# A change to a kernel

A Trainium2 kernel in raw Bass. Each change is traced through the code before it is run; then its result is given, and at the end why.

## The inputs

From the reference program:

~~~python
D_MODEL = 1024
BATCH = 1
SEQ = 256
DEPTH = 2
GRID_W = 64
CTX_LEN = 256
LN_EPS = 1e-5
HEAD_DIM = 64
N_HEADS_A = D_MODEL // (2 * HEAD_DIM)
V_DIM = 2 * HEAD_DIM
QK_W = N_HEADS_A * 2 * HEAD_DIM
V_W = N_HEADS_A * V_DIM
ATTN_OUT = V_W
ATTN_SCALE = HEAD_DIM ** -0.5
Q_BLOCK = 128
ROPE_BASE = 10000.0
ROPE_AXIS_PAIRS = HEAD_DIM // 4
CHUNK = 128
SGU_GROUPS = 4
SGU_W = D_MODEL // 2
SGU_GC = SGU_W // SGU_GROUPS
AB_IN = 2 * QK_W + V_W + 2 * SGU_W
AB_OUT = ATTN_OUT + SGU_W
AB_SPLITS = [QK_W, 2 * QK_W, 2 * QK_W + V_W, 2 * QK_W + V_W + SGU_W]
POOL_WINDOWS = (2, 4, 8, 16)
N_POOL_GROUPS = len(POOL_WINDOWS)
POOL_W = D_MODEL
POOL_GC = POOL_W // N_POOL_GROUPS
P_HEADS = 8
N_KEYS = 128
N_EXPERTS = N_KEYS * N_KEYS
P_TOPK = 16
D_KEY = 256
D_KEY_HALF = D_KEY // 2
PEER_BLOCK = 128
N_MIXERS = 2
N_MOBA = (DEPTH + 1) // 2
N_GDN = DEPTH // 2
MOBA_HEAD_DIM = 128
MOBA_HEADS = D_MODEL // MOBA_HEAD_DIM
MOBA_WIDTH = MOBA_HEADS * MOBA_HEAD_DIM
MOBA_BLOCK = 256
def setup_inputs(seed=0):
    out = dict(first_inputs(seed))
    for name, value in second_inputs(seed + 1).items():
        if name != "x":
            out[name + "_2"] = value
    return out
def setup_inputs(seed=0):
    import zlib
    import numpy as np
    out = dict(_drawn_inputs(seed))
    spreads = {}
    factors = {'ada_b': 2.736,
     'diff_lam': 5.426,
     'diff_norm_g': 7.489,
     'sgu_ln_g': 8.0,
     'sgu_ln_b': 29.767,
     'sgu_b': 7.094,
     'pool_scale': 4.979,
     'ln_g_2': 11.692,
     'ln_b_2': 12.06,
     'gdn_norm_w_2': 49.764}
    for name, (base, spread) in spreads.items():
        noise = np.random.default_rng([zlib.crc32(name.encode()), seed]).standard_normal(out[name].shape)
        drawn = base * np.exp(spread * noise) if base else spread * noise
        out[name] = __import__('jax').numpy.asarray(drawn.astype(out[name].dtype))
    for name, factor in factors.items():
        out[name] = (out[name] * factor).astype(out[name].dtype)
    return out
~~~

## The kernel

This version passes the check below. Parts that the changes do not touch are left out, as marked.

~~~python
import math
import numpy as np
import concourse.bass as bass
from concourse import mybir
F = mybir.dt.float32
U32 = mybir.dt.uint32
ALU = mybir.AluOpType
ACT = mybir.ActivationFunctionType
AX = mybir.AxisListType.X
NEG = -1e30
ALPHA = 4.0 ** 0.25
F16 = mybir.dt.float16
R = mybir.dt.float32r
# ... lines 14 to 74 left out
    at, out = 0, {}
# ... lines 76 to 106 left out
    def up(self):
        self.n += 1
        return self.sem
    def at(self, k):
        assert k > 0
        return self.sem, self.base + k
    def now(self):
        return self.sem, self.n
class Signals(dict):
# ... lines 116 to 122 left out
    def of(self, *names):
        return [self[x] for x in names]
    def here(self, *names):
        for x in names:
            if x not in self:
                self.passing.add(x)
        return [self[x] for x in names]
# ... lines 130 to 135 left out
def build(nc, w, cst_d, prm_d, rows_d, cnd_d, x_d, xT_d, cT_d, sguw_d, lng_d, out_d):
    pe, dve, act, pool, sp = nc.tensor, nc.vector, nc.scalar, nc.gpsimd, nc.sync
    sg = Signals(nc)
# ... lines 139 to 156 left out
    PS = nc.alloc_psum_tensor("PS", [128, 8, 512], F)
# ... lines 158 to 165 left out
        at, n = CONST_AT[name]
        return CP[:, at:at + n]
    ident, ones, iota, iota16 = cp("ident"), cp("ones"), cp("iota"), cp("iota16")
    def prm(name):
        at, n = PRM_AT[name]
        return PR[:, at:at + n]
    def row(name):
        at, n = ROW_AT[name]
# ... lines 174 to 189 left out
    def slot_of(kind, i):
        s = ITEM[kind, i] % RING
        return ring[:, s * 2048:(s + 1) * 2048]
    def loaded(kind, i):
        n = ITEM[kind, i]
        return full[n % RING], 16 * (n // RING + 1)
    def read_of(kind, i):
        return was_read[ITEM[kind, i] % RING]
    def read_done(kind, i):
        n = ITEM[kind, i]
        return was_read[n % RING], n // RING + 1
    def sp_ring():
        for n, (kind, i) in enumerate(STREAM):
            s = n % RING
            src = w[kind][i]
            if n >= RING:
                sp.wait_ge(was_read[s], n // RING)
            sp.dma_start(ring[:, s * 2048:s * 2048 + src.shape[1]], src).then_inc(full[s], 16)
# ... lines 208 to 227 left out
    def projT3(hi, lo, b, HH, HL, out, ready=lambda c: None):
        h3, l3 = (z.rearrange("p (c f) -> p c f", c=8) for z in (hi, lo))
        sl = slice(b * 128, (b + 1) * 128)
        for c in range(8):
            ready(c)
            t = mm3(out, (h3[:, c, sl], l3[:, c, sl]), (HH[:, c, :], HL[:, c, :]), c == 0, c == 7)
        return t
    def projR3(hi, lo, tb, HH, HL, out, ready=lambda c: None):
        h3, l3 = (z.rearrange("p (c f) -> p c f", c=8) for z in (hi, lo))
        sl = slice(tb * 128, (tb + 1) * 128)
# ... lines 238 to 241 left out
    def transpose4(bank, src, k0=0):
        for j in range(4):
            t = pe.transpose(PS[:, bank, j * 128:(j + 1) * 128], src(j), ident)
        return t
    def dve_ada(kind, n, cond, cols):
        wt = slot_of(kind, n)
        dve.wait_ge(*loaded(kind, n))
# ... lines 249 to 252 left out
        t.then_inc(read_of(kind, n), 1)
    def dve_ada_end(kind, n, cols, bias, scales):
        dve.wait_ge(*read_done(kind, n))
# ... lines 256 to 259 left out
    def dve_gate(cols, work):
        diagonal, = sg.of("gate_diagonal")
        dve.tensor_tensor(work.rearrange("p (c m) -> p c m", c=8), ident.unsqueeze(1).to_broadcast([128, 8, 128]),
                          cols.unsqueeze(2).to_broadcast([128, 8, 128]), ALU.mult).then_inc(diagonal.up(), 1)
    def pe_gate(work, banks):
        diagonal, sums = sg.of("gate_diagonal", "gate_sums")
# ... lines 266 to 268 left out
    def act_gate(banks):
        sums, gate = sg.of("gate_sums", "gate")
# ... lines 271 to 273 left out
    def pool_ln(i):
        ln, moved = sg.of("ln_loaded", "ln_done")
        if i:
            pool.wait_ge(*moved.now())
        for j in range(2):
            src = lng_d[2 * i + j:2 * i + j + 1, :].rearrange("a d -> (a d)").partition_broadcast(128)
            pool.dma_start(LN[:, 1024 * j:1024 * j + 1024], src).then_inc(ln.sem, 16)
# ... lines 281 to 283 left out
    def dve_ln(i, y_of, order=TILES, gated=None, mod=None):
        st, mv, rs, nm = ln_parts()
        gate, var, sd, nrm, moved = sg.of("gate", "ln_var", "ln_sd", "ln_shift", "ln_done")
# ... lines 287 to 294 left out
        dve.wait_ge(*(gated or gate.at(1)))
# ... lines 296 to 302 left out
        for k, (tb, nh) in enumerate(order):
            sl = slice(nh * 512, nh * 512 + 512)
            dve.wait_ge(*y_of(k))
            dve.tensor_tensor(tmp[:, tb, sl], PS[:, YB[tb][nh], :], GR[:, sl], ALU.mult).then_inc(d.up(), 1)
            dve.wait_ge(*d.now())
            dve.scalar_tensor_tensor(xs[:, tb, sl], xs[:, tb, sl], ALPHA, tmp[:, tb, sl],
# ... lines 309 to 315 left out
            dve.bn_stats(st[:, o:o + 6], xs[:, tb, sl]).then_inc(d.up(), 1)
# ... lines 317 to 325 left out
    def dve_ln_gain(i, after):
        ln, moved = sg.of("ln_loaded", "ln_done")
        dve.wait_ge(ln.sem, 32 * (i + 1))
        for tb in range(2):
# ... lines 330 to 335 left out
    def act_ln():
        st, mv, rs, nm = ln_parts()
        var, sd, nrm, scale = sg.of("ln_var", "ln_sd", "ln_shift", "ln_scaled")
# ... lines 339 to 349 left out
    def pe_turn():
        scale, turned, part = sg.of("ln_scaled", "x_turned", "turned_part")
        for tb in range(2):
            pe.wait_ge(*scale.at(tb + 1))
            for c in range(8):
                at = c % 2 * 256 + tb * 128
                t = pe.transpose(PS[:, 4 + c // 2, at:at + 128], xs[:, tb, c * 128:(c + 1) * 128], ident)
# ... lines 357 to 361 left out
    def act_hT(i, HH):
        sc, sh = FM[:, 0:8], FM[:, 8:16]
        h_dve, h_hi = sg.of("h_dve", "h_hi")
# ... lines 365 to 371 left out
        def high(q, *ready):
            act.wait_ge(*ready)
            act.copy(HH[:, 2 * q:2 * q + 2, :], hT[:, 2 * q:2 * q + 2, :]).then_inc(h_hi.up(), 1)
        one = scaled(1)
        high(0, *h_dve.at(1))
        high(1, *one)
        three = scaled(3)
        high(2, *h_dve.at(2))
        high(3, *three)
    def dve_hT(i, HH, HL):
        sc, sh = FM[:, 0:8], FM[:, 8:16]
        h_dve, h_hi, h_lo = sg.of("h_dve", "h_hi", "h_lo")
# ... lines 384 to 389 left out
        for q in range(4):
            dve.wait_ge(*h_hi.at(q + 1))
            c = slice(2 * q, 2 * q + 2)
            dve.tensor_tensor(HL[:, c, :], hT[:, c, :], HH[:, c, :].bitcast(F), ALU.subtract).then_inc(h_lo.up(), 1)
# ... lines 394 to 396 left out
    class Parts:
# ... lines 398 to 400 left out
        def of(self, m):
            return self.slots[m % self.n]
    NEXT = ["wq0", "pin", "wq1", "min", "gin"]
    def act_next(i, b, *slot_free):
        split, = sg.of("split")
        act.wait_ge(*loaded(NEXT[i], b))
        act.wait_ge(*slot_free)
        act.copy(HI[:, 2048 * b:2048 * b + 2048], slot_of(NEXT[i], b)).then_inc(split.up(), 1)
    def dve_next(i, b):
        split, = sg.of("split")
        dve.wait_ge(split.sem, 2 * i + b + 1)
        dve.tensor_tensor(LO[:, 2048 * b:2048 * b + 2048], slot_of(NEXT[i], b), HI[:, 2048 * b:2048 * b + 2048].bitcast(F),
                          ALU.subtract).then_inc(read_of(NEXT[i], b), 1)
    def act_hi(parts, kind, i, m, *slot_free):
        hi, = sg.of("hi")
        act.wait_ge(*loaded(kind, i))
        if m >= parts.n:
            act.wait_ge(*slot_free)
        act.copy(parts.of(m)[0], slot_of(kind, i)).then_inc(hi.up(), 1)
    def dve_lo(parts, kind, i, m):
        hi, = sg.of("hi")
        h, l = parts.of(m)
        dve.wait_ge(*hi.at(m + 1 - parts.first))
        dve.tensor_tensor(l, slot_of(kind, i), h.bitcast(F), ALU.subtract).then_inc(read_of(kind, i), 1)
    def pool_lo(parts, kind, i, m):
        hi, = sg.of("hi")
# ... lines 427 to 433 stand in the diff
            hi, lo = parts.of(m0 + n)
# ... lines 435 to 440 stand in the diff
                sl = slice(tb * 128, (tb + 1) * 128)
                o = PS[:, YB[tb][nh], :]
                for c in range(4):
                    kc = kg * 4 + c
                    t = mm3(o, (HH[:, kc, sl], HL[:, kc, sl]), (h3[:, c, :], l3[:, c, :]), kc == 0, kc == 7)
                if kg:
                    t.then_inc(y.up(), 1)
                elif tb:
                    t.then_inc(group.up(), 1)
    def rows3_end(n, groups):
        y, group = sg.of("y_done", "group")
        return y.at(n + 1) if n % 2 else group.at(groups + n // 2 + 1)
    condT = prm("cond").rearrange("p (c z) -> p c z", z=2)
    ar = Arena()
    qT = ar.get("qT", 2048, "p (h t) -> p h t", h=8)
# ... lines 456 to 485 left out
    def pe_start():
        silu, mod_rows, rows_in, mod_cols = sg.here("silu", "mod_rows", "rows_in", "mod_cols")
        def turn(q):
            pe.wait_ge(*rows_in.at(q + 1))
            for o in range(4 * q, 4 * q + 4):
                t = pe.transpose(PS[:, 4, 2 * o:2 * o + 2], rows2[:, 128 * o:128 * o + 128], ident[0:2, 0:2])
            t.then_inc(mod_cols.up(), 1)
        pe.wait_ge(*silu.at(1))
        for n in range(8):
            wt = slot_of("adn", n).rearrange("p (c f) -> p c f", c=8)
            pe.wait_ge(*loaded("adn", n))
            for c in range(8):
                t = mm(PS[0:2, n // 2, n % 2 * 256:n % 2 * 256 + 256], condT[:, c, :], wt[:, c, :], c == 0, c == 7)
            t.then_inc(read_of("adn", n), 1)
# ... lines 500 to 504 left out
    def act_start():
        silu, x_in, x_hi, rows_in = sg.here("silu", "x_in", "x_hi", "rows_in")
        act.wait_ge(fetched["prm"], 16)
        act.activation(prm("cond"), prm("cond"), ACT.Silu).then_inc(silu.up(), 1)
        act.wait_ge(fetched["c"], 16)
        act.activation(CR[:, :], CR[:, :], ACT.Silu).then_inc(silu.up(), 1)
        for q in range(4):
            act.wait_ge(*read_done("adn", 2 * q + 1))
# ... lines 513 to 521 left out
    def dve_start():
# ... lines 523 to 525 left out
        both = PS[:, 4, 0:32].rearrange("p (o z) -> p z o", z=2)
# ... lines 527 to 538 left out
        for q in range(2):
            dve.wait_ge(*x_hi.at(q + 1))
            c = slice(4 * q, 4 * q + 4)
            dve.tensor_tensor(XL[:, c, :], hT[:, c, :], XH[:, c, :].bitcast(F), ALU.subtract).then_inc(x_lo.up(), 1)
    def dve_context():
# ... lines 544 to 549 left out
        dve.tensor_tensor(YL, hcT, YH.bitcast(F), ALU.subtract).then_inc(x_lo.up(), 1)
# ... lines 551 to 566 left out
    def dve_unit_norm():
        lam_sum, evac, var = sg.here("lam_sum", "evac", "unit_var")
# ... lines 569 to 575 left out
        dve.wait_ge(*evac.at(8))
        for tb in range(2):
# ... lines 578 to 588 left out
    def dve_unit_v():
# ... lines 590 to 592 left out
        dve.tensor_tensor(lam[:, 2:3], lam[:, 0:1], lam[:, 1:2], ALU.subtract).then_inc(d.up(), 1)
# ... lines 594 to 599 left out
        for tb in range(2):
            dve.tensor_scalar(gv[:, tb, :], gv[:, tb, :], mv[:, 2 * tb:2 * tb + 1], rs[:, tb:tb + 1],
                              ALU.subtract, ALU.mult).then_inc(d.up(), 1)
# ... lines 603 to 606 left out
    def pe_unit_mix():
        v, mixed = sg.here("unit_v", "unit_mixed")
        pe.wait_ge(fetched["sguw"], 16)
        for tb in range(2):
            pe.wait_ge(*v.at(tb + 1))
            for g4 in range(4):
                sl = slice(g4 * 128, (g4 + 1) * 128)
                t = mm(PS[:, 6 + tb, sl], sguw[:, g4, :], gv[:, tb, sl], True, True)
            t.then_inc(mixed.up(), 1)
    def dve_unit_gate():
        mixed, u = sg.here("unit_mixed", "unit_gated")
        for tb in range(2):
            dve.wait_ge(*mixed.at(tb + 1))
            for g4 in range(4):
                sl = slice(g4 * 128, (g4 + 1) * 128)
                t = dve.scalar_tensor_tensor(gu[:, tb, sl], PS[:, 6 + tb, sl], prm("sgub")[:, g4:g4 + 1],
# ... lines 623 to 626 left out
        for tb in range(2):
# ... lines 628 to 631 left out
        for tb in range(2):
# ... lines 633 to 635 left out
    def dve_unit_lo():
        u_hi, = sg.here("unit_hi")
        for tb in range(2):
            sl = slice(tb * 128, (tb + 1) * 128)
            dve.wait_ge(*u_hi.at(tb + 1))
            dve.tensor_tensor(UL[:, :, sl], PS[:, 6 + tb, :].rearrange("p (g q) -> p g q", g=4),
                              UH[:, :, sl].bitcast(F), ALU.subtract).then_inc(d.up(), 1)
    def pe_ab():
        x_lo, group, evac, rot, sin = sg.here("x_lo", "group", "evac", "rotated", "rope_sin")
        def rotate(r):
            i = AB_OF_ROPE[r]
            pe.wait_ge(*evac.at(i + 1))
# ... lines 648 to 650 left out
        for m, n in enumerate(AB_ORDER):
            hi, lo = ab.of(m)
            pe.wait_ge(*read_done("abin", n))
# ... lines 654 to 657 left out
            for i, z, b, r in ab_of(n):
                H, L = (XH, XL) if z == "x" else (YH, YL)
                if i >= 6:
                    was = AB_GROUPS[i - 6][3]
                    pe.wait_ge(*(evac.at(i - 5) if was is None else sin.at(was + 1)))
# ... lines 663 to 671 left out
    def act_ab():
        group, evac, rot, cos = sg.here("group", "evac", "rotated", "rope_cos")
        def hi(m):
            act_hi(ab, "abin", AB_ORDER[m], m, *(group.at(AB_ENDS[m - 2]) if m >= 2 else ()))
        for m, n in enumerate(AB_ORDER):
# ... lines 677 to 680 left out
            for i, z, b, r in ab_of(n):
                act.wait_ge(*group.at(i + 1))
                src = PS[:, i % 6, 0:256]
                at = n % 4 * 256
                if r is not None:
# ... lines 686 to 688 left out
                    act.copy(raws[r % 2], src).then_inc(evac.up(), 1)
                elif n < 8:
                    act.copy(kT[:, (2 * n + b) % 8, 0:256], src).then_inc(evac.up(), 1)
                elif n < 12:
                    act.copy(va[:, (2 if z == "x" else 0) + b, at:at + 256], src).then_inc(evac.up(), 1)
                else:
                    act.activation(gg[:, b, at:at + 256], src, ACT.Gelu_apprx_tanh).then_inc(evac.up(), 1)
# ... lines 696 to 699 left out
    def dve_ab():
        evac, rot, cos, sin, add = sg.here("evac", "rotated", "rope_cos", "rope_sin", "rope_add")
        def rotate(r):
            i = AB_OF_ROPE[r]
            dst, tm = rope_dst(r), tms[r % 2]
            dve.wait_ge(*evac.at(i + 1))
# ... lines 706 to 766 left out
    UNITS = [(h, qb) for h in range(8) for qb in range(2)]
    NU = len(UNITS)
    def about_hi(m):
        n, (out_hi,) = ABOUT_ORDER[m], sg.here("out_hi")
        act.wait_ge(*loaded("about", n))
        if m >= 2:
            act.wait_ge(*about_end(m - 2))
        act.copy(bo.of(m)[0], slot_of("about", n)).then_inc(out_hi.up(), 1)
    def about_lo(m):
        n, (out_hi,) = ABOUT_ORDER[m], sg.here("out_hi")
        dve.wait_ge(*out_hi.at(m + 1))
        dve.tensor_tensor(bo.of(m)[1], slot_of("about", n), bo.of(m)[0].bitcast(F), ALU.subtract).then_inc(
# ... lines 779 to 782 left out
    def pe_attention():
        s_, e_, comb, tr, at_, o_, oc = sg.here(
            "scores", "exps", "combined", "p_turned", "p_kept", "o_done", "o_kept")
        for step in range(NU + 3):
            u = step
            if u < NU:
                h, qb = UNITS[u]
                for m in range(2):
                    i = 2 * u + m
                    if i >= 4:
                        pe.wait_ge(*e_.at(i - 3))
# ... lines 794 to 796 left out
            if 0 <= u < NU:
# ... lines 798 to 800 left out
                transpose4(4 + u % 2, lambda j: pA[u % 2][:, j * 128:(j + 1) * 128]).then_inc(tr.up(), 1)
            u = step - 3
            if 0 <= u < NU:
                h, qb = UNITS[u]
                pe.wait_ge(*at_.at(u + 1))
                if u >= 2:
                    pe.wait_ge(*oc.at(u - 1))
# ... lines 808 to 810 left out
                t.then_inc(o_.up(), 1)
    def dve_attention():
        s_, mx, e_, comb, o_, oc = sg.here("scores", "maxima", "exps", "combined", "o_done", "o_kept")
        for step in range(NU + 3):
            u = step
            if u < NU:
                s8 = stt[u % 3]
                for m in range(2):
# ... lines 819 to 824 left out
                    dve.tensor_scalar(s8[:, 2 + m:3 + m], s8[:, m:m + 1], -0.125, None, ALU.mult).then_inc(mx.up(), 1)
            u = step - 1
            if 0 <= u < NU:
                s8, P, Am = stt[u % 3], pP[u % 3], pA[u % 2]
                dve.wait_ge(*e_.at(2 * u + 2))
# ... lines 830 to 839 left out
            if 0 <= u < NU:
                h, qb = UNITS[u]
# ... lines 842 to 846 left out
    def act_attention():
        mx, e_, comb, tr, at_, o_, oc, sq = sg.here(
            "maxima", "exps", "combined", "p_turned", "p_kept", "o_done", "o_kept", "o_squares")
        for step in range(NU + 4):
# ... lines 851 to 867 left out
            if 0 <= u < NU:
                h, qb = UNITS[u]
# ... lines 870 to 879 left out
    def dve_head_norm():
        ms, rms, normed, sq, oc = sg.here("o_ms", "o_rms", "o_normed", "o_squares", "o_kept")
# ... lines 882 to 895 left out
    def pe_about():
        normed, tr, kept, y, gate, part, lo, e_ = sg.here(
            "o_normed", "o_turned", "o_in", "y_done", "gate", "part_done", "o_lo", "exps")
        def item(m):
# ... lines 900 to 902 left out
            for tb in range(2):
                sl = slice(tb * 128, (tb + 1) * 128)
# ... lines 905 to 923 left out
    def dve_about():
        y, tr, o_hi, lo = sg.here("y_done", "o_turned", "o_in", "o_lo")
# ... lines 926 to 937 left out
    def act_about():
        ms, rms, tr, kept = sg.here("o_ms", "o_rms", "o_turned", "o_in")
# ... lines 940 to 963 left out
    def peer(layer, gate_cols, next_mod, extra, pool_extra=None, act_extra=None):
        ar = Arena()
        sp_ = Parts(2)
        HH, HL = (ar.get("h_part", 2048, "p (c t) -> p c t", dt=R, c=8) for _ in range(2))
# ... lines 968 to 1160 left out
        def dve_route():
# ... lines 1162 to 1202 left out
            dve.tensor_tensor(e3, b3, b3[:, :, 0:1].to_broadcast([128, 16, 16]), ALU.subtract).then_inc(exps_.up(), 1)
# ... lines 1204 to 1214 left out
            dve.tensor_tensor(gT[:, 1, :], gf, gT[:, 0, :], ALU.subtract).then_inc(g_lo.up(), 1)
# ... lines 1216 to 1284 left out
        def act_v(s, kind, i, b):
            act.wait_ge(*loaded(kind, i))
# ... lines 1287 to 1294 left out
            act.copy(v_at(s)[0], half(kind, i, b)).then_inc(v_hi.up(), 1)
# ... lines 1296 to 1298 left out
        def dve_last_v(m):
# ... lines 1300 to 1303 left out
            if m % 2:
                dve.tensor_tensor(l, half(down_, m // 2, 1), h.bitcast(F), ALU.subtract).then_inc(read_of(down_, m // 2), 1)
            else:
                dve.tensor_tensor(l, half(down_, m // 2, 0), h.bitcast(F), ALU.subtract).then_inc(v_lo.up(), 1)
        def dve_gated(s, between=lambda: None):
# ... lines 1309 to 1318 left out
            dve.tensor_tensor(Cl, Cs[s % 2], Ch.bitcast(F), ALU.subtract).then_inc(c_lo.up(), 1)
# ... lines 1320 to 1324 left out
        def pe_down(s):
# ... lines 1326 to 1328 left out
            if s < N0:
                pe.wait_ge(*read_done(uv, s))
            elif (s - N0) % 2:
                pe.wait_ge(*read_done(down_, (s - N0) // 2))
            else:
                pe.wait_ge(*v_lo.at((s - N0) // 2 + 1))
            for tb in range(2):
                sl = slice(tb * 128, (tb + 1) * 128)
# ... lines 1337 to 1394 left out
        def dve_experts():
# ... lines 1396 to 1406 left out
            def u_lo_of(s):
                h, l = u_at(s + LEAD)
                dve.wait_ge(*u_hi.at(s + LEAD + 1))
                dve.tensor_tensor(l, half(uv, s, 0), h.bitcast(F), ALU.subtract).then_inc(u_lo.up(), 1)
# ... lines 1411 to 1414 left out
            for s in range(128):
                if s < N0:
# ... lines 1417 to 1420 left out
                    dve.tensor_tensor(l, half(uv, s, 1), h.bitcast(F), ALU.subtract).then_inc(read_of(uv, s), 1)
# ... lines 1422 to 1467 left out
    def pool_cond():
        pool.wait_ge(*read_done("ada1", 23))
        pool.dma_start(CR[:, :], cnd_d[2].partition_broadcast(128)).then_inc(fetched["c2"], 16)
    def act_cond():
        act.wait_ge(fetched["c2"], 16)
        act.activation(CR[:, :], CR[:, :], ACT.Silu).then_inc(sg["cond2"].up(), 1)
# ... lines 1474 to 1478 left out
    HH, HL = (ar.get("h_part", 2048, "p (c t) -> p c t", dt=R, c=8) for _ in range(2))
# ... lines 1480 to 1483 left out
    def pe_pool():
        group, evac, mixed, m_in, e_mm, e_in, h_lo, e_lo = sg.here(
            "group", "evac", "mixed", "m_in", "e_done", "e_in", "h_lo", "e_lo")
        gate, = sg.here("gate")
        for n in range(4):
            hi, lo = pl.of(n)
            pe.wait_ge(*read_done("pin", n))
            for tb in range(2):
                projR3(hi, lo, tb, HH, HL, PS[:, 2 * n + tb, 0:256], *([pe_h] if n + tb == 0 else [])).then_inc(group.up(), 1)
        pe.wait_ge(*evac.at(8))
# ... lines 1494 to 1501 left out
        wt = slot_of("pgrp", 0).rearrange("p (g c e) -> p g c e", g=4, c=2)
        pe.wait_ge(*loaded("pgrp", 0))
        pe.wait_ge(*m_in.at(8))
        for c in range(8):
# ... lines 1506 to 1510 left out
            else:
                t.then_inc(read_of("pgrp", 0), 1)
        pe_rows3(pl, "pout", 4, HH, HL, lambda tb: pe.wait_ge(*e_lo.at(4)))
    def act_pool():
        group, evac, mixed, m_in, e_mm, e_in, e_hi = sg.here("group", "evac", "mixed", "m_in", "e_done", "e_in", "e_hi")
        def hi(n):
            act_hi(pl, "pin", n, n, *group.at(2 * n - 2))
        act_hT(1, HH)
        for n in range(4):
            if 1 <= n < 3:
                hi(n + 1)
            for tb in range(2):
                act.wait_ge(*group.at(2 * n + tb + 1))
                act.copy(z[:, tb, n * 256:(n + 1) * 256], PS[:, 2 * n + tb, 0:256]).then_inc(evac.up(), 1)
# ... lines 1525 to 1529 left out
        for c in range(8):
            act.wait_ge(*(e_mm.at(c + 1) if c < 7 else read_done("pgrp", 0)))
            act.activation(eT[:, c, :], PS[:, c, 0:256], ACT.Copy, scale=prm("psc")[:, c:c + 1]).then_inc(e_in.up(), 1)
            if c % 2:
                act.wait_ge(*e_in.at(c + 1))
                act.copy(HH[:, c - 1:c + 1, :], eT[:, c - 1:c + 1, :]).then_inc(e_hi.up(), 1)
        act_hi(pl, "pout", 1, 5, *group.at(8))
        for n in (2, 3):
            act_hi(pl, "pout", n, 4 + n, *rows3_end(n - 2, 8))
        act_next(2, 0, *rows3_end(2, 8))
        act_ln()
        act_next(2, 1, *rows3_end(3, 8))
    def dve_pool():
        e_hi, e_lo, y, evac = sg.here("e_hi", "e_lo", "y_done", "evac")
        dve_hT(1, HH, HL)
# ... lines 1545 to 1549 left out
        for q in range(4):
            dve.wait_ge(*e_hi.at(q + 1))
            c = slice(2 * q, 2 * q + 2)
            dve.tensor_tensor(HL[:, c, :], eT[:, c, :], HH[:, c, :].bitcast(F), ALU.subtract).then_inc(e_lo.up(), 1)
# ... lines 1554 to 1569 left out
    sg.stage()
    dve.wait_ge(*sg["cond2"].now())
    def dve_mod2():
        for l in range(2):
            dve_ada_end(f"ad2{l}", 11, mod2[l], prm(f"a2{l}"), (8,))
    peer(1, mod1[:, 40:48], (mod2[0][:, 8:16], mod2[0][:, 0:8]),
         [lambda n=n, l=l: dve_ada(f"ad2{l}", n, CR[:, :], mod2[l]) for l in range(2) for n in range(12)]
         + [dve_mod2])
    ar = Arena()
    mo = Parts(2, tuple(ar.get("third", 2048, dt=R) for _ in range(2)))
    HH, HL = (ar.get("h_part", 2048, "p (c t) -> p c t", dt=R, c=8) for _ in range(2))
    qT = ar.get("qT", 2048, "p (h t) -> p h t", h=8)
    kT = ar.get("kT", 2048, "p (h t) -> p h t", h=8)
    va = ar.get("va", 2048, "p (b e) -> p b e", b=2)
    zT = ar.get("zT", 2048, "p (h t) -> p h t", h=8)
    oT = ar.get("oT", 2048, "p (h t) -> p h t", h=8)
# ... lines 1586 to 1592 stand in the diff
                i = 2 * n + b
                if i >= 6:
                    pe.wait_ge(*evac.at(i - 5))
                out = PS[:, i % 6, 0:256]
                t = projR3(hi, lo, b, HH, HL, out) if 8 <= n < 12 else projT3(hi, lo, b, HH, HL, out, *([pe_h] if i == 0 else []))
                t.then_inc(group.up(), 1)
            if n == 8:
                pe_gate(TMP[:, 0:1024], [6, 7])
    def act_moba():
        group, evac = sg.here("group", "evac")
# ... lines 1603 to 1610 stand in the diff
                h = i % 8
                src = PS[:, i % 6, 0:256]
# ... lines 1613 to 1629 stand in the diff
            if n == 8:
                dve_gate(mod2[0][:, 16:24], TMP[:, 0:1024])
    def pool_moba():
        pool.wait_ge(*turned_bank(3, 3))
        pool.dma_start(cm, cst_d[:, CONST_AT["causal"][0]:CONST_AT["causal"][0] + 128]).then_inc(fetched["causal"], 16)
        pool_ln(4)
    pe_moba()
    act_moba()
    dve_moba()
    pool_moba()
    meet()
    gate_moba = sg["gate"].now()
    sg.stage()
    SC2 = 128.0 ** -0.5
# ... lines 1644 to 1653 stand in the diff
                h, qb = UNITS[u]
                nk = 128 * (qb + 1)
# ... lines 1656 to 1669 stand in the diff
                h, qb = UNITS[u]
                pe.wait_ge(*kept.at(u + 1))
                if u >= 2:
                    pe.wait_ge(*oc.at(u - 1))
                for j in range(qb + 1):
# ... lines 1675 to 1686 stand in the diff
            if u < NU:
                h, qb = UNITS[u]
                nk = 128 * (qb + 1)
                Sm, s4 = sS2[u % 3], stt2[u % 4]
                dve.wait_ge(*s_.at(u + 1))
                if u >= 3:
                    dve.wait_ge(*tr.at(u - 2))
                if qb:
                    dve.tensor_tensor(Sm[:, nk - 128:nk], PS[:, u % 3, nk - 128:nk], cm, ALU.add)
                    dve.tensor_copy(Sm[:, 0:128], PS[:, u % 3, 0:128]).then_inc(s_in.up(), 1)
                else:
                    dve.tensor_tensor(Sm[:, 0:128], PS[:, u % 3, 0:128], cm, ALU.add).then_inc(s_in.up(), 1)
                dve.wait_ge(*s_in.at(u + 1))
                if u >= 4:
                    dve.wait_ge(*nrm.at(u - 3))
                dve.tensor_reduce(s4[:, 0:1], Sm[:, 0:nk], AX, ALU.max).then_inc(d.up(), 1)
                dve.wait_ge(*d.now())
                dve.tensor_scalar(s4[:, 1:2], s4[:, 0:1], -SC2, None, ALU.mult).then_inc(mx.up(), 1)
            u = step - 1
            if 0 <= u < NU:
                h, qb = UNITS[u]
                nk = 128 * (qb + 1)
                Sm, s4 = sS2[u % 3], stt2[u % 4]
                dve.wait_ge(*e_.at(u + 1))
                dve.reciprocal(s4[:, 3:4], s4[:, 2:3]).then_inc(d.up(), 1)
                dve.wait_ge(*d.now())
                dve.tensor_scalar(Sm[:, 0:nk], Sm[:, 0:nk], s4[:, 3:4], None, ALU.mult).then_inc(nrm.up(), 1)
            u = step - 3
            if 0 <= u < NU:
# ... lines 1716 to 1745 stand in the diff
                h, qb = UNITS[u]
                nk = 128 * (qb + 1)
                Sm, s4 = sS2[u % 3], stt2[u % 4]
                act.wait_ge(*mx.at(u + 1))
                act.activation(Sm[:, 0:nk], Sm[:, 0:nk], ACT.Exp, bias=s4[:, 1:2], scale=SC2,
                               accum_out=s4[:, 2:3]).then_inc(e_.up(), 1)
            u = step - 2
            if 0 <= u < NU:
                h, qb = UNITS[u]
                nk = 128 * (qb + 1)
# ... lines 1756 to 1772 stand in the diff
    pe_moba2()
    dve_moba2()
    act_moba2()
    pe_turn()
    ar.close()
    sg.stage()
    ar = Arena()
    Y = ar.get("Y", 6144, "p (n t) -> p n t", n=24)
    Z = ar.get("Z", 2048, "p (t e) -> p t e", t=2)
    gc0 = CONST_AT["utri"][0]
    GC = ar.get("GC", CONST_AT["gdn_end"][0] - gc0)
    EG = ar.get("EG", 17)
    D = ar.get("D", 2048, "p (n e) -> p n e", n=16)
    DT = ar.get("DT", 2048, "p (n e) -> p n e", n=16)
    ar2 = Arena()
    cvs = [ar2.get("cv", 260)[:, 0:259] for _ in range(4)]
    gd = Parts(2, tuple(ar2.get("third", 2048, dt=R) for _ in range(2)))
    HH, HL = (ar2.get("h_part", 2048, "p (c t) -> p c t", dt=R, c=8) for _ in range(2))
    def gc(name):
        at, n = CONST_AT[name]
# ... lines 1793 to 1813 left out
    GDN_AT = {x: i for i, x in enumerate(GDN_BANKS)}
    def pe_gdn():
        group, evac, sq, ssum, normed, recip, root, ab_mm, g_in, cum, gcol, dbank, dread, h_lo = sg.here(
            "group", "evac", "squares", "sums", "normed", "reciprocals", "roots", "ab_done", "g_ready", "cumulated",
            "g_cols", "d_done", "d_read", "h_lo")
        def bank_free(i):
            if i >= 6:
                what, k = GDN_BANKS[i - 6]
                pe.wait_ge(*(evac.at(k + 1) if what == "group" else normed.at(k + 1)))
        for n in range(16):
            hi, lo = gd.of(n)
            pe.wait_ge(*read_done("gin", n))
            for b in range(2):
# ... lines 1827 to 1829 left out
                t = projR3(hi, lo, b, HH, HL, out) if n >= 12 else projT3(hi, lo, b, HH, HL, out, *([pe_h] if i == 0 else []))
                t.then_inc(group.up(), 1)
            if n == 0:
                pe.wait_ge(*loaded("gab", 0))
                wt = slot_of("gab", 0)[:, 0:128].rearrange("p (c f) -> p c f", c=8)
# ... lines 1835 to 1837 left out
                t.then_inc(read_of("gab", 0), 1)
# ... lines 1839 to 1857 left out
            if n in DECAY_AT:
# ... lines 1859 to 1863 left out
                elif k == 1:
# ... lines 1865 to 1868 left out
    def act_gdn():
        group, evac, sq, ssum, conv, root = sg.here("group", "evac", "squares", "sums", "convolved", "roots")
# ... lines 1871 to 1874 left out
        act_hT(4, HH)
# ... lines 1876 to 1884 left out
        for n in range(16):
            if n + 2 < 16:
                hi(n + 2)
            while done < min(2 * n, 24):
                act.wait_ge(*conv.at(done + 1))
                act.activation(Y[:, done, :], Y[:, done, :], ACT.Silu).then_inc(a.up(), 1)
# ... lines 1891 to 1896 left out
            if n in (13, 15):
                act.wait_ge(*(sg["d_read"].at(2) if n == 13 else d_diff.at(1)))
                m = slice(0, 8) if n == 13 else slice(8, 16)
# ... lines 1900 to 1905 left out
            for b in range(2):
                i = 2 * n + b
                src = PS[:, GDN_AT["group", i] % 6, 0:256]
                act.wait_ge(*group.at(i + 1))
                if n >= 12:
                    m = (n - 12) * 256
                    act.activation(Z[:, b, m:m + 256], src, ACT.Silu).then_inc(evac.up(), 1)
# ... lines 1913 to 1915 left out
                act.copy(cvs[i % 4][:, 3:259], src)
                act.activation(Y[:, i, :], src, ACT.Copy, scale=cw[:, i, 3:4]).then_inc(evac.up(), 1)
            if n in (5, 9):
                act.wait_ge(*ssum.at(1 if n == 5 else 2))
                act.wait_ge(*eps_in.at(1))
                act.wait_ge(*read_done("gab", 0))
                act.activation(rnorm(n // 9), PS[0:4, 6, :], ACT.Sqrt, bias=eps[0:4, :]).then_inc(root.up(), 1)
    def dve_gdn():
        spread, normed, recip, evac, conv, a_in, b_in, g_sp, g_ea, g_in, cum, gcol, dbank, dread, d_diff, d_exp, root, eps_in = sg.here(
            "spread", "normed", "reciprocals", "evac", "convolved", "a_biased", "b_in", "softplus", "a_exp", "g_ready", "cumulated", "g_cols", "d_done",
            "d_read", "d_diff", "d_exp", "roots", "eps_in")
        dve_hT(4, HH, HL)
        dve_next(4, 1)
        ab_ = PS[:, 7, 0:32].rearrange("p (t s h) -> p t s h", t=2, s=2)
        dve.wait_ge(*read_done("gab", 0))
# ... lines 1931 to 1951 left out
        for n in range(16):
            if n + 2 < 16:
                dve_lo(gd, "gin", n + 2, n + 2)
            for b in range(2):
# ... lines 1956 to 1959 left out
                dve.wait_ge(*evac.at(i + 1))
# ... lines 1961 to 1989 left out
            if n in DECAY_AT:
# ... lines 1991 to 1995 left out
                for h4 in range(4):
                    m = n0 + h4
                    src = PS[:, bk, h4 * 128:(h4 + 1) * 128]
# ... lines 1999 to 2004 left out
            if n == 13:
                dve.wait_ge(*dread.at(4))
                dve.tensor_tensor(EG[:, 0:8], glast, gcm[:, 0:8], ALU.subtract).then_inc(d_diff.up(), 1)
# ... lines 2008 to 2130 left out
    def dve_inverse():
# ... lines 2132 to 2142 left out
        def first_x(u):
            sl = slice(4 * u, 4 * u + 4)
            dve.wait_ge(*l_in.at(u + 1))
            dve.tensor_tensor(Xm[:, sl, :], Lm[:, sl, :], b16(gc("m1"), 4), ALU.mult).then_inc(d.up(), 1)
            dve.wait_ge(*d.now())
            dve.tensor_tensor(Xm[:, sl, :], b16(ident, 4), Xm[:, sl, :], ALU.subtract).then_inc(x0.up(), 1)
        def first_nt(u):
            sl = slice(4 * u, 4 * u + 4)
            dve.wait_ge(*lt_in.at(u + 1))
            dve.tensor_tensor(NTs[0][:, sl, :], LT[:, sl, :], b16(gc("mt2"), 4), ALU.mult).then_inc(nt.up(), 1)
# ... lines 2153 to 2163 left out
        for li, b in enumerate(LEVELS):
# ... lines 2165 to 2168 left out
            for q in range(4):
                sl = slice(4 * q, 4 * q + 4)
# ... lines 2171 to 2198 left out
    HH, HL = (ar3.get("h_part", 2048, "p (c t) -> p c t", dt=R, c=8) for _ in range(2))
# ... lines 2200 to 2202 left out
    def head_mm(bank, x, y, at_x, at_y, first=True, last=True):
# ... lines 2204 to 2206 left out
    def pe_delta():
        u_mm, w_mm, s_mm, o_mm, v_mm = sg.here("u_done", "w_done", "state_done", "o_done", "v_done")
        u_in, w_in, s_in, v_in, o_in, nrm, tr = sg.here(
# ... lines 2210 to 2242 left out
    def act_delta():
        u_mm, s_mm, o_mm, v_mm = sg.here("u_done", "state_done", "o_done", "v_done")
        u_in, s_in, v_in, o_in, sq, ms, rms, tr, o_hi = sg.here(
# ... lines 2246 to 2285 left out
    def dve_delta():
        w_mm, w_in, sq, ms, rms, nrm, tr, o_hi, o_lo, v_in, y = sg.here(
# ... lines 2288 to 2325 left out
    for tb in range(2):
# ... lines 2327 to 2355 left out
        return nc.dram_tensor(name, x.shape, F, kind="ExternalInput").ap()
# ... lines 2357 to 2398 left out
~~~

## The check

Each version is built for the chip and then run in the instruction-level simulator with its race detector on. The run must end, and the outputs must be finite and agree with the reference within bounds. A version can fail by a data race, a semaphore race, a deadlock, NaN or inf, wrong values, a read of memory that it has not written, or a refusal by the build. The simulator fills memory that was never written with NaN and refuses most reads of bytes that still belong to an earlier tile.

## Change 1, to the kernel above

~~~diff
--- before.py
+++ after.py
@@ -427,7 +427,7 @@
         h, l = parts.of(m)
         pool.wait_ge(*hi.at(m + 1 - parts.first))
         pool.tensor_tensor(l, slot_of(kind, i), h.bitcast(F), ALU.subtract).then_inc(read_of(kind, i), 1)
-    def pe_rows3(parts, kind, m0, HH, HL, k_first):
+    def pe_rows3(parts, kind, m0, HH, HL, k_first, k_item=lambda n: None):
         y, = sg.of("y_done")
         group, = sg.of("group")
         for n in range(4):
@@ -435,6 +435,7 @@
             h3, l3 = (z.rearrange("p (c f) -> p c f", c=4) for z in (hi, lo))
             nh, kg = n // 2, n % 2
             pe.wait_ge(*read_done(kind, n))
+            k_item(n)
             for tb in range(2):
                 if n == 0:
                     k_first(tb)
@@ -1586,7 +1587,7 @@
     cm = ar.get("cm", 128)
     def pe_moba():
         group, evac = sg.here("group", "evac")
-        for n in range(16):
+        for n in range(12):
             hi, lo = mo.of(n)
             pe.wait_ge(*read_done("min", n))
             for b in range(2):
@@ -1603,8 +1604,8 @@
         def hi(n):
             act_hi(mo, "min", n, n, *(group.at(2 * n - 4) if n >= 3 else ()))
         act_hT(3, HH)
-        for n in range(16):
-            if n + 2 < 16:
+        for n in range(12):
+            if n + 2 < 14:
                 hi(n + 2)
             for b in range(2):
                 i = 2 * n + b
@@ -1613,17 +1614,15 @@
                 act.wait_ge(*group.at(i + 1))
                 if n < 8:
                     act.copy((qT if n < 4 else kT)[:, h, :], src).then_inc(evac.up(), 1)
-                elif n < 12:
+                else:
                     act.copy(va[:, b, (n - 8) * 256:(n - 7) * 256], src).then_inc(evac.up(), 1)
-                else:
-                    act.activation(zT[:, h, :], src, ACT.Silu).then_inc(evac.up(), 1)
             if n == 8:
                 act_gate([6, 7])
     def dve_moba():
         dve_hT(3, HH, HL)
         dve_next(3, 1)
-        for n in range(16):
-            if n + 2 < 16:
+        for n in range(12):
+            if n + 2 < 14:
                 dve_lo(mo, "min", n + 2, n + 2)
             if n == 0:
                 dve_ln_gain(3, turned_of(3))
@@ -1644,10 +1643,29 @@
     sS2 = [ar.get("S", 256) for _ in range(3)]
     pT2 = [ar.get("PT", 384) for _ in range(2)]
     stt2 = [SM[:, 8 * i:8 * i + 4] for i in range(4)]
-    OUT_AT = {3: 0, 7: 1}
+    Z_AT = {2 * k + 1: k for k in range(8)}
+    SPLIT_AT = {0: ("min", 14), 5: ("min", 15), 9: ("mout", 0), 13: ("mout", 1)}
+    def weights_at(kind, i):
+        return mo.of(i if kind == "min" else 16 + i)
+    def weights_free(kind, i):
+        z_mm, = sg.here("z_done")
+        if kind == "min":
+            return z_mm.at(2) if i == 15 else ()
+        return z_mm.at(4 + 2 * i) if i < 3 else rows3_end(0, 0)
+    def act_weights(kind, i):
+        w_hi, = sg.here("weights_hi")
+        act.wait_ge(*loaded(kind, i))
+        act.wait_ge(*weights_free(kind, i)) if weights_free(kind, i) else None
+        act.copy(weights_at(kind, i)[0], slot_of(kind, i)).then_inc(w_hi.up(), 1)
+    def dve_weights(kind, i, k):
+        w_hi, = sg.here("weights_hi")
+        h_, l_ = weights_at(kind, i)
+        dve.wait_ge(*w_hi.at(k))
+        dve.tensor_tensor(l_, slot_of(kind, i), h_.bitcast(F), ALU.subtract).then_inc(read_of(kind, i), 1)
     def pe_moba2():
         s_, s_in, nrm, tr, kept, o_, oc, o_lo = sg.here(
             "scores", "s_in", "normed", "p_turned", "p_kept", "o_done", "o_kept", "o_lo")
+        z_mm, z_in = sg.here("z_done", "z_in")
         for step in range(NU + 3):
             u = step
             if u < NU:
@@ -1656,14 +1674,22 @@
                 if u >= 3:
                     pe.wait_ge(*s_in.at(u - 2))
                 mm(PS[:, u % 3, 0:nk], qT[:, h, qb * 128:(qb + 1) * 128], kT[:, h, 0:nk], True, True).then_inc(s_.up(), 1)
+            if step in Z_AT:
+                k = Z_AT[step]
+                n, b = 12 + k // 2, k % 2
+                if b == 0:
+                    pe.wait_ge(*read_done("min", n))
+                if k:
+                    pe.wait_ge(*z_in.at(k))
+                projT3(*mo.of(n), b, HH, HL, PS[:, 5, b * 256:b * 256 + 256]).then_inc(z_mm.up(), 1)
             u = step - 2
             if 0 <= u < NU:
                 h, qb = UNITS[u]
                 pe.wait_ge(*nrm.at(u + 1))
-                if u >= 3:
-                    pe.wait_ge(*kept.at(u - 2))
+                if u >= 2:
+                    pe.wait_ge(*kept.at(u - 1))
                 for j in range(qb + 1):
-                    t = pe.transpose(PS[:, 3 + u % 3, j * 128:(j + 1) * 128], sS2[u % 3][:, j * 128:(j + 1) * 128], ident)
+                    t = pe.transpose(PS[:, 3 + u % 2, j * 128:(j + 1) * 128], sS2[u % 3][:, j * 128:(j + 1) * 128], ident)
                 t.then_inc(tr.up(), 1)
             u = step - 3
             if 0 <= u < NU:
@@ -1675,12 +1701,11 @@
                     t = mm(PS[:, 6 + u % 2, 0:128], va[:, j, h * 128:(h + 1) * 128], pT2[u % 2][:, j * 128:(j + 1) * 128],
                            j == 0, j == qb)
                 t.then_inc(o_.up(), 1)
-        pe.wait_ge(*o_lo.at(4))
-        pe_rows3(mo, "mout", 16, HH, HL, lambda tb: None)
+        pe_rows3(mo, "mout", 16, HH, HL, lambda tb: pe.wait_ge(*o_lo.at(2)), lambda n: pe.wait_ge(*o_lo.at(4)) if n == 1 else None)
     def dve_moba2():
         s_, s_in, mx, e_, nrm, o_, oc, o_hi, o_lo, y = sg.here(
             "scores", "s_in", "maxima", "exps", "normed", "o_done", "o_kept", "o_hi", "o_lo", "y_done")
-        tr, = sg.here("p_turned")
+        tr, z_silu, o_z = sg.here("p_turned", "z_silu", "o_gated")
         dve.wait_ge(fetched["causal"], 16)
         for step in range(NU + 3):
             u = step
@@ -1716,30 +1741,30 @@
                 h, qb = UNITS[u]
                 sl = slice(qb * 128, (qb + 1) * 128)
                 dve.wait_ge(*o_.at(u + 1))
-                dve.tensor_tensor(oT[:, h, sl], PS[:, 6 + u % 2, 0:128], zT[:, h, sl], ALU.mult).then_inc(oc.up(), 1)
-                if h % 2 and qb:
-                    c = slice(h - 1, h + 1)
-                    dve.wait_ge(*o_hi.at(h // 2 + 1))
-                    dve.tensor_tensor(HL[:, c, :], oT[:, c, :], HH[:, c, :].bitcast(F), ALU.subtract).then_inc(o_lo.up(), 1)
-            if step in OUT_AT:
-                n = OUT_AT[step]
-                h_, l_ = mo.of(16 + n)
-                dve.wait_ge(*sg["out_hi"].at(n + 1))
-                dve.tensor_tensor(l_, slot_of("mout", n), h_.bitcast(F), ALU.subtract).then_inc(read_of("mout", n), 1)
+                dve.tensor_copy(oT[:, h, sl], PS[:, 6 + u % 2, 0:128]).then_inc(oc.up(), 1)
+            if step in SPLIT_AT:
+                dve_weights(*SPLIT_AT[step], list(SPLIT_AT).index(step) + 1)
+        def gated(c):
+            dve.wait_ge(*z_silu.at(c + 1))
+            dve.wait_ge(*oc.at(4 * c + 4))
+            dve.tensor_tensor(oT[:, 2 * c:2 * c + 2, :], oT[:, 2 * c:2 * c + 2, :], zT[:, 2 * c:2 * c + 2, :],
+                              ALU.mult).then_inc(o_z.up(), 1)
+        def low(c):
+            m = slice(2 * c, 2 * c + 2)
+            dve.wait_ge(*o_hi.at(c + 1))
+            dve.tensor_tensor(HL[:, m, :], oT[:, m, :], HH[:, m, :].bitcast(F), ALU.subtract).then_inc(o_lo.up(), 1)
+        gated(0)
+        for c in range(4):
+            if c < 3:
+                gated(c + 1)
+            low(c)
         for n in (2, 3):
-            h_, l_ = mo.of(16 + n)
-            dve.wait_ge(*sg["out_hi"].at(n + 1))
-            dve.tensor_tensor(l_, slot_of("mout", n), h_.bitcast(F), ALU.subtract).then_inc(read_of("mout", n), 1)
+            dve_weights("mout", n, 3 + n)
         dve_ln(4, lambda k: y.at(k + 1), gated=gate_moba, mod=(mod2[1][:, 8:16], mod2[1][:, 0:8]))
         dve_next(4, 0)
     def act_moba2():
-        mx, e_, tr, kept, o_, oc, o_hi, out_hi = sg.here(
-            "maxima", "exps", "p_turned", "p_kept", "o_done", "o_kept", "o_hi", "out_hi")
-        def out(n):
-            act.wait_ge(*loaded("mout", n))
-            if n == 3:
-                act.wait_ge(*rows3_end(0, 0))
-            act.copy(mo.of(16 + n)[0], slot_of("mout", n)).then_inc(out_hi.up(), 1)
+        mx, e_, tr, kept, o_, oc, o_hi, z_mm, z_in, z_silu, o_z = sg.here(
+            "maxima", "exps", "p_turned", "p_kept", "o_done", "o_kept", "o_hi", "z_done", "z_in", "z_silu", "o_gated")
         for step in range(NU + 3):
             u = step
             if u < NU:
@@ -1756,17 +1781,26 @@
                 act.wait_ge(*tr.at(u + 1))
                 if u >= 2:
                     act.wait_ge(*o_.at(u - 1))
-                act.copy(pT2[u % 2][:, 0:nk], PS[:, 3 + u % 3, 0:nk]).then_inc(kept.up(), 1)
-            u = step - 3
-            if 0 <= u < NU:
-                h, qb = UNITS[u]
-                if h % 2 and qb:
-                    act.wait_ge(*oc.at(u + 1))
-                    act.copy(HH[:, h - 1:h + 1, :], oT[:, h - 1:h + 1, :]).then_inc(o_hi.up(), 1)
-            if step in OUT_AT:
-                out(OUT_AT[step])
-        out(2)
-        out(3)
+                act.copy(pT2[u % 2][:, 0:nk], PS[:, 3 + u % 2, 0:nk]).then_inc(kept.up(), 1)
+            if step - 1 in Z_AT:
+                k = Z_AT[step - 1]
+                act.wait_ge(*z_mm.at(k + 1))
+                act.copy(zT[:, k, :], PS[:, 5, k % 2 * 256:k % 2 * 256 + 256]).then_inc(z_in.up(), 1)
+            if step in SPLIT_AT:
+                act_weights(*SPLIT_AT[step])
+        def silu(c):
+            act.wait_ge(*z_in.at(2 * c + 2))
+            act.activation(zT[:, 2 * c:2 * c + 2, :], zT[:, 2 * c:2 * c + 2, :], ACT.Silu).then_inc(z_silu.up(), 1)
+        def high(c):
+            act.wait_ge(*o_z.at(c + 1))
+            act.copy(HH[:, 2 * c:2 * c + 2, :], oT[:, 2 * c:2 * c + 2, :]).then_inc(o_hi.up(), 1)
+        silu(0)
+        for c in range(4):
+            if c < 3:
+                silu(c + 1)
+            high(c)
+        act_weights("mout", 2)
+        act_weights("mout", 3)
         act_next(4, 0, *rows3_end(2, 0))
         act_ln()
         act_next(4, 1, *rows3_end(3, 0))
~~~

### Trace

1. Hunks in order.
   - `pe_rows3` gains `k_item`, called after `read_done`.
   - `pe_moba`, `act_moba` and `dve_moba` run 12 items instead of 16, and weight splits stop at item 13.
   - New helpers: `Z_AT`, `SPLIT_AT`, `weights_at`, `weights_free`, `act_weights`, `dve_weights`, with semaphore `weights_hi`.
   - `pe_moba2` makes z in PSUM bank 5 (`z_done`, `z_in`). Its transposes shrink from banks 3..5 to 3..4. `o_lo.at(4)` at the end is split into 2, then 4.
   - `dve_moba2` copies o plainly, gates later (`o_gated`) and then writes HL.
   - `act_moba2` evacuates z, applies Silu in SBUF (`z_silu`) and then writes HH.

2. Slots of `mo`. `group.at(2 * n - 4) if n >= 3` frees the slot of item n-3, so there are three slots.
   - Items 12 and 13 are still split in the first stage: hi(12) waits group 20 (item 9) and hi(13) waits group 22 (item 10). Their lows follow at n = 10 and 11.
   - Item 14 takes slot 2, last read by item 11. `weights_free` gives `()`. Is item 11 finished? `act_moba` waits `group.at(i + 1)` up to i = 23, that is group 24, on the same engine, and `meet()` follows. Ordered.

3. The later weights.
   - min 15 goes to slot 0, read by item 12 in z k = 0, 1; `z_mm.at(2)` matches.
   - mout 0 is item 16, slot 1, last read by item 13 (k = 2, 3), at(4).
   - mout 1 is slot 2, item 14, at(6). mout 2 is slot 0, item 15, at(8).
   - mout 3 is item 19, slot 1, held by mout 0. `rows3_end(0, 0)` is group.at(1), raised when row item 0 ends.
   - The low halves follow `weights_hi`, so the same waits cover them. Indices 1..4 come from the dict order, and 5 and 6 from `3 + n`. All agree with ACT's order.
   - `pe_rows3` reads `parts.of(16 + n)`, the same slots as `weights_at`.

4. Does the interleaving deadlock? z k sits at PE step 2k+1, and ACT evacuates it at step 2k+2.
   - Step 0: DVE raises `maxima` 1, ACT does exp 0 then the min 14 high half, and DVE then waits `weights_hi` 1. No cycle.
   - Step 5: PE's k = 2 needs z_in 2, which ACT gives at step 4 (k = 1). ACT's min 15 wants z_done 2, from PE step 3. DVE waits `weights_hi` 2 after its own maxima and norm work, so PE's transpose of unit 3 (nrm 4, DVE step 4) is not held.
   - Step 9: k = 4 needs `read_done("min", 14)`, from DVE step 0. mout 0 wants z_done 4, PE step 7.
   - Step 13: k = 6 needs min 15 (DVE step 5). mout 1 wants z_done 6, PE step 11.
   - Last z: k = 7 at PE step 15, ACT step 16, inside range(19).
   - The `sp_ring` reads keep the order 14, 15, mout 0, 1, 2, 3. The definition of `STREAM` is left out; consumption order as printed is unchanged.

5. PSUM.
   - Scores use 0..2, transposes 3..4, z 5, o 6..7, so the live sets are disjoint.
   - Transpose u reuses the bank of u-2. `kept.at(u - 1)` is the count after kept of unit u-2, which is right: for u = 2 it is kept 1, for u = 15 kept 14.
   - ACT's kept of u-2 needs `o_done` u-3, that is unit u-4 at PE step u-1, before PE step u+2.
   - z in bank 5: k = 1 writes columns 256..511 while k = 0 was read from 0..255. A matmul beside an ACT read in one bank would collide. `pe.wait_ge(*z_in.at(k))` waits for that read.
   - For k = 0, bank 5 was last used by i = 23, whose evacuation precedes `meet()`.
   - Clearing the bank's written bits at each group start harms nothing: the clear touches bits, not data (the Trainium skill, PSUM page), and no other group is open there.

6. HH and HL now carry h longer, since every z projection reads all eight chunks. Can `high(0)` overwrite HH before z k = 7 ends? ACT passed `z_mm.at(8)` at step 16 before leaving its loop, so no. `low(c)` waits `o_hi.at(c + 1)`, which follows it.

7. The gating chain.
   - zT row k equals the old `h = i % 8` for i = 24..31.
   - `silu(c)` waits z_in 2c+2, covering rows 2c and 2c+1. `gated(c)` waits z_silu c+1 and oc 4c+4, that is units 4c..4c+3, heads 2c and 2c+1. c = 0 gives 4 and c = 3 gives 16.
   - ACT order is silu 0, silu 1, high 0, silu 2, high 1; DVE order is gated 0, gated 1, low 0, gated 2, low 1. Each wait looks to something earlier on the other queue.
   - The DVE multiply has fp32 SBUF operands, and `tensor_copy` reads one PSUM source. Both are legal. Values equal o times silu(z), as before, rounded into HH at the same point.

8. The output rows. Item 0 (kg = 0) reads chunks 0..3, made by low 0 and low 1, hence o_lo 2. Item 1 reads chunks 4..7, and `k_item` waits o_lo 4 before them. Items 2 and 3 follow.
   - Could `YB` banks still be read when o_lo is only 2? `YB` is left out, so every bank is checked.
   - Scores were read by DVE before its loop ended. Banks 3 and 4 were evacuated, since PE waited kept 16. Bank 5 was read before ACT's `high`.
   - For banks 6 and 7, the copies for oc 13..16 stand in front of gated 0 on VectorE. `gated(2)` waits only oc 12, yet low 1 raises its semaphore later on the same queue. The PSUM page calls the VectorE queue strict FIFO; that alone speaks of issue. The printed counts of `oc` themselves rest on increments arriving in order, and low 1 needs ACT's o_hi 2, which needs o_gated 2 from instructions behind those copies. An earlier read outstanding past that chain is not shown by any line.

9. Removed waits. The old `out_hi` waits are replaced by `weights_hi`, and the old `o_hi`, raised in the loop once per pair of heads, by the tail. `act_next(4, 0)` writes slot 0 after `rows3_end(2, 0)` (item 18, slot 0), and `act_next(4, 1)` writes slot 1 after item 19. Both still match. `hi` is raised two times fewer; `at` is relative to `base`, whose reset in `stage` is left out. The new names are created by `here`, and a few more semaphores should fit, though the total cannot be formed.

10. Weighing: no fault was met. The riskiest new access is the rewriting of HH and HL while they still feed the z projections, closed by `act.wait_ge(*z_mm.at(k + 1))` at k = 7. Next is the earlier start on `YB` with o_lo 2. The forecast is that the version passes, with doubt left on the unseen `Signals` and `YB` lines.

Verdict before the run: it passes the check (chance of passing: 85 in 100).

### Result

The version passed the check. It also gave the right result on a Trainium2 chip.

## Why change 1 passed

A near version failed with a data race:

~~~text
PsumBankConflict: PSUM bank conflict (core 0): Activation READ(PS) and the earlier PE WRITE(PS) both use PSUM bank 5, partitions 0-31, and nothing orders them: the earlier instruction is PE instruction #16758 and engine Activation is only synchronized with PE instructions through #16738.
Prior Instruction I-30676 :  PE Matmult out=[dt.float32@PS_set+2816:[[4096, 128], [1, 256]]] in=[dt.float32r@h_part143_set+1536:[[2048, 128], [1, 256]], dt.float32r@HI_set+1664:[[4096, 128], [1, 128]]] start_tensor_calc=False stop_tensor_calc=False tile_size=(128, 128) tile_position=(0, 0) 
[cut]
~~~

From that version to this one:

~~~diff
--- before.py
+++ after.py
@@ -1680,6 +1680,6 @@
                 if b == 0:
                     pe.wait_ge(*read_done("min", n))
-                if k >= 2:
-                    pe.wait_ge(*z_in.at(k - 1))
+                if k:
+                    pe.wait_ge(*z_in.at(k))
                 projT3(*mo.of(n), b, HH, HL, PS[:, 5, b * 256:b * 256 + 256]).then_inc(z_mm.up(), 1)
             u = step - 2
@@ -1782,5 +1782,5 @@
                 if u >= 2:
                     act.wait_ge(*o_.at(u - 1))
-                act.copy(pT2[u % 2][:, 0:nk], PS[:, 3 + u % 3, 0:nk]).then_inc(kept.up(), 1)
+                act.copy(pT2[u % 2][:, 0:nk], PS[:, 3 + u % 2, 0:nk]).then_inc(kept.up(), 1)
             if step - 1 in Z_AT:
                 k = Z_AT[step - 1]
~~~

Bank 5 now takes all eight z projections in alternate halves, columns 0..255 and 256..511. The halves do not overlap, but the PSUM page forbids two engines in one bank and 32-partition quadrant at once, even at different columns. So projection k must wait until ScalarE has copied projection k-1 out. `pe.wait_ge(*z_in.at(k))` does that: count k is raised by the copy of k-1.

The near version had `z_in.at(k - 1)` and only for `k >= 2`, which protects a half against being overwritten but leaves the neighbour's read open. Its message fits. `PS_set+2816` is 5*512 + 256, the upper half of bank 5, so an odd k. `HI_set+1664` is 6*256 + 128: weight slot 0, b = 1, c = 6, so k = 1 or k = 7.

The message does not name the reading instruction. The near version's ScalarE reads bank 5 in the z copies and, through `3 + u % 3`, in the copy to `pT2` for u = 2, 5, 8, 11 and 14. The latter are ordered against the projections k = 1 and k = 7: the copies for u = 2 and later wait for a transpose that PE issues after k = 1, and before k = 7 PE waits `kept` 12, which covers u = 11, while the copy for u = 14 waits for a transpose after k = 7. That leaves the z copies, and the counts fit the copy of k = 0. Taking three matmuls per `mm3` (its body is left out), #16738 fits the transpose of unit 0, then comes one score matmul, then 18 matmuls for c = 0..5, and #16758 opens c = 6 of k = 1. With `if k:` that whole projection stands behind `z_in` 1. The second hunk mends another fault, which this message does not report: PE already wrote the transposes to bank `3 + u % 2`, while ScalarE still read bank `3 + u % 3`, so for u = 2 it took bank 5 instead of bank 3.

The deciding rule is on the PSUM page, and the message enforces it.

The trace in hindsight. The forecast was right. Step 5 decided it: it saw that k = 1 writes columns 256..511 while k = 0 is read from 0..255, called that a collision, and closed it with `pe.wait_ge(*z_in.at(k))`. 

Step 9 rested on left-out lines: the reset of `base` in `stage`, and "a few more semaphores should fit", which was a guess. Step 4 left `STREAM` unseen, and step 8 left `YB` unseen and checked every bank instead. The passing run settles these for this version, and it also settles the early start of the output rows at `o_lo` 2.

To carry over. When a change puts alternating outputs of one engine into two halves of one PSUM bank, check that each write waits for the other engine's read of the previous half, not only for the last read of its own half.
